# A change to a kernel

A Trainium2 kernel in raw Bass. Each change is traced through the code before it is run; then its result is given, and at the end why.

## The inputs

From the reference program:

~~~python
D_MODEL = 1024
BATCH = 1
SEQ = 256
DEPTH = 2
D_MIX = D_MODEL
GROUP_W = D_MIX // 4
HEAD_DIM = 64
GLA_HEADS = GROUP_W // HEAD_DIM
GLA_GATE_RANK = 16
GLA_GATE_NORMALIZER = 16.0
GLA_CHUNK = 64
FOX_HEADS = GROUP_W // HEAD_DIM
FOX_BLOCK = 128
SSM_HEADS = GROUP_W // HEAD_DIM
SSM_HEAD_DIM = HEAD_DIM
SSM_GROUPS = 2
SSM_STATE = 128
SSM_CONV = 4
SSM_CHUNK = 128
SSM_XBC = GROUP_W + 2 * SSM_GROUPS * SSM_STATE
SC_GROUPS = 4
SC_CONV = 3
D_FF = 2816
EPS = 1e-6
GLA_COLS = 4 * GROUP_W + GLA_GATE_RANK
FOX_COLS = 3 * GROUP_W + FOX_HEADS
SSM_COLS = GROUP_W + SSM_XBC + SSM_HEADS
SC_COLS = 3 * GROUP_W
IN_COLS = GLA_COLS + FOX_COLS + SSM_COLS + SC_COLS
NSA_HEADS = 8
NSA_KV_HEADS = 2
NSA_GROUP = NSA_HEADS // NSA_KV_HEADS
MOBA_HEADS = 8
MIX_WIDTH = (NSA_HEADS + MOBA_HEADS) * HEAD_DIM
ROT_DIM = HEAD_DIM // 4
ROPE_THETA = 500000.0
CMP_LEN = 32
CMP_STRIDE = 16
CMP_HIDDEN = 256
SLC_BLOCK = 64
SLC_TOPN = 16
WINDOW = 512
MOBA_BLOCK = 256
MOBA_TOPK = 3
def setup_inputs(seed=0):
    out = dict(first_inputs(seed))
    for name, value in second_inputs(seed + 1).items():
        if name != "x":
            out[name + "_2"] = value
    return out
def setup_inputs(seed=0):
    import zlib
    import numpy as np
    out = dict(_drawn_inputs(seed))
    spreads = {}
    factors = {'ffn1_norm': 3.231,
     'gla_b_gate': 3.86,
     'gla_norm': 8.0,
     'fox_b_forget': 2.673,
     'fox_q_norm': 6.02,
     'fox_k_norm': 7.46,
     'fox_out_norm': 4.628,
     'ssm_conv_b': 3.214,
     'ssm_norm': 4.972,
     'sc_out_norm': 5.037,
     'ffn2_norm': 5.89,
     'norm_ffn1_2': 8.0,
     'norm_mix_2': 8.0,
     'pos_ck_2': 8.0,
     'pos_cv_2': 18.985,
     'norm_ffn2_2': 8.0,
     'norm_final_2': 7.847}
    for name, (base, spread) in spreads.items():
        noise = np.random.default_rng([zlib.crc32(name.encode()), seed]).standard_normal(out[name].shape)
        drawn = base * np.exp(spread * noise) if base else spread * noise
        out[name] = jnp.asarray(drawn.astype(out[name].dtype))
    for name, factor in factors.items():
        out[name] = (out[name] * factor).astype(out[name].dtype)
    return out
~~~

## The kernel

This version passes the check below. Parts that the changes do not touch are left out, as marked.

~~~python
from contextlib import ExitStack
import numpy as np
import concourse.bass as bass
from concourse import mybir
F32 = mybir.dt.float32
F32R = mybir.dt.float32r
I32 = mybir.dt.int32
ALU = mybir.AluOpType
ACT = mybir.ActivationFunctionType
AX = mybir.AxisListType.X
P = 128
SEQ, D, FF, DEPTH = 256, 1024, 2816, 2
NT = SEQ // P
KD = D // P
GW, HD, H = 256, 64, 4
# ... lines 16 to 19 left out
RING = 6
AHEAD = 4
STEPS = FF // P
FFN_SLOTS = 3 * STEPS
# ... lines 24 to 33 left out
NCMP = 15
NCT = 16
# ... lines 36 to 47 left out
    for name, width in fields:
# ... lines 49 to 53 left out
PAR1, PAR1_W = columns([("convw", 24), ("convb", 6), ("scw", 6), ("skip", 4), ("rbias", 1), ("ralog", 1), ("gbg", 2),
                        ("fqg", HD), ("fkg", HD), ("gup", GW), ("ygain", D)])
PAR2, PAR2_W = columns([("posk", NCT), ("posv", NCT), ("ck2", 4 * HD), ("cv2", 2 * HD)])
class Turns:
    def __init__(self):
        self.of, self.count, self.fulls = {}, [0] * 8, [0] * 8
    def add(self, name, bank, by_slot=None, times=1):
        self.of[name] = (bank, self.count[bank], self.fulls[bank], by_slot)
# ... lines 62 to 81 stand in the diff
            t.add(("wo", T, half), 4 + 2 * T + half, by_slot=end if (T, half) == (NT - 1, 1) else None)
def attention_turns(t, units, s_banks, pt_banks, o_bank):
    for u in range(units + 2):
# ... lines 85 to 99 left out
    for name, bank in (("ssd_xs", 5), ("ssd_b", 6), ("rowsT", 7), ("gla_kend", 4), ("ssd_sc", 3), ("ssd_seg0", 0),
                       ("ssd_seg1", 1), ("ssd_seg2", 2), ("ssd_seg3", 7), ("gla_att0", 5), ("gla_att1", 6), ("gla_kv", 2), ("fox_q", 7), ("fox_k", 4),
                       ("ssd_st", 3), ("ssd_y", 0), ("ssd_yoff", 1), ("gla_o", 5), ("sc_t", 6)):
# ... lines 103 to 119 left out
    for name, bank in (("kc", 4), ("vc", 5), ("cmp_s", 6), ("cmp_pt", 7), ("cmp_o0", 4), ("cmp_o1", 5)):
# ... lines 121 to 127 left out
class Layer:
    def __init__(self, l, blk):
        self.l, self.blk = l, blk
        self.turns = TURNS2 if blk else TURNS1
        pos = positions(MIX2 if blk else MIX1)
# ... lines 133 to 138 stand in the diff
        b, k, _, _ = self.turns.of[name]
        return b, self.l * self.turns.count[b] + (self.blk * DEPTH * TURNS1.count[b] + k)
    def fulls(self, name):
        b, _, k, _ = self.turns.of[name]
        return self.l * self.turns.fulls[b] + (self.blk * DEPTH * TURNS1.fulls[b] + k)
    def raw_use(self, n):
        place = self.pos[n] % RING
        per = [sum(p % RING == place for p in positions(m)) for m in (MIX1, MIX2)]
        return place, self.l * per[self.blk] + (self.blk * DEPTH * per[0] + sum(p % RING == place for p in self.pos[:n]))
    def before(self, n):
        p = self.pos[n] - RING
# ... lines 150 to 156 stand in the diff
        def sem(name):
            return ctx.enter_context(nc.semaphore(name))
        raw = sb("raw", [P, RING, SLOT])
        whi = sb("whi", [P, RING, SLOT], F32R)
        wlo = sb("wlo", [P, RING, SLOT], F32R)
        x = sb("x", [P, NT, D])
# ... lines 163 to 173 stand in the diff
        mix = sb("mix", [P, MIX_W])
        bank = [ctx.enter_context(nc.psum_tensor(f"bank{b}", [P, 512], F32)) for b in range(8)]
        def c_(name):
# ... lines 177 to 181 left out
        ident = c_("ident")
# ... lines 183 to 213 left out
        s_x, s_con, s_par, s_gain, s_out = sem("x_loaded"), sem("con_loaded"), sem("par_loaded"), sem("gain_loaded"), sem("out_stored")
        s_raw = [sem(f"raw_loaded{i}") for i in range(RING)]
        hi_done = sem("hi_done")
        split_done = sem("split_done")
        slot_used = sem("slot_used")
        bank_full = [sem(f"bank_full{b}") for b in range(8)]
# ... lines 220 to 227 stand in the diff
        sm_max = sem("sm_max")
        events = {}
        def ev(name):
            if name not in events:
                events[name] = sem(name)
            return events[name]
        def wait_full(eng, L, name):
            b, _, _, by_slot = L.turns.of[name]
            if by_slot is None:
                eng.wait_ge(bank_full[b], L.fulls(name) + 1)
            else:
                eng.wait_ge(slot_used, L.slot0 + (by_slot + 1 + RING))
        def wait_drained(eng, L, name):
            b, k = L.bank(name)
            eng.wait_ge(bank_read[b], k + 2)
        def claim(pe, L, name):
# ... lines 244 to 249 stand in the diff
            ins.then_inc(bank_full[L.bank(name)[0]], 1)
        def drained(L, name, ins):
            ins.then_inc(bank_read[L.bank(name)[0]], 1)
        class Own:
            def __init__(self, eng, done, L):
                self.eng, self.done, self.L, self.n = eng, done, L, 0
            def step(self, ins):
                self.n += 1
                ins.then_inc(self.done, 1)
            def wait(self):
                self.eng.wait_ge(self.done, self.L.chain0 + self.n)
            def link(self, ins):
                self.step(ins)
                self.wait()
            def close(self):
                assert self.n <= CHAIN, self.n
                self.eng.sem_inc(self.done, CHAIN - self.n)
        def raw_of(m):
            if m in (Q0, Q1):
# ... lines 269 to 276 stand in the diff
            def snap(value):
                return value if isinstance(value, int) else sp.snap(value)
            def load(L, n, i=0):
                place, uses = L.raw_use(n)
                slot = snap(L.slot0 + n + RING * i)
# ... lines 282 to 316 stand in the diff
                layer(l, 1)
# ... lines 318 to 337 stand in the diff
                    mm = pe.matmul(out, lo, thi[:, k, :], start=False, stop=(k == KD - 1))
                mm.then_inc(slot_used, 1)
            def tm_pair(L, n, out):
                wait_slot(L, n + 1)
                for T in range(NT):
                    for k in range(KD):
# ... lines 344 to 350 left out
                        if T == NT - 1 and k % 4 == 3:
                            mm.then_inc(slot_used, 1)
            def acc_slot(L, n, ahi, alo, acc, first, last, i=0):
# ... lines 354 to 364 stand in the diff
                        pe.matmul(o, alo[:, T * P:(T + 1) * P], hi, start=False, stop=False)
                        mm = pe.matmul(o, ahi[:, T * P:(T + 1) * P], lo, start=False, stop=last)
# ... lines 367 to 385 stand in the diff
                accs = lambda T, half: ("acc", f, T, half)
# ... lines 387 to 399 stand in the diff
                    gate_up(5, 0, i + 1, i)
                    down(7, 1, i)
                    gate_up(8, 1, i + 1, i)
                    down(10, 2, i)
                down(FFN_SLOTS - 1, STEPS - 1, last=True)
            def project_out(L, first_slot):
                if L.blk:
# ... lines 407 to 418 stand in the diff
                    if u < units:
                        out = claim(pe, L, ("s", u))
# ... lines 421 to 439 left out
            def first_mixer(L):
                lrT = m1("lrT", SEQ)
                for m in range(IP1):
                    out = claim(pe, L, ("ip", m))
                    n = FFN_SLOTS + 2 * m
# ... lines 445 to 451 stand in the diff
                        wait_drained(pe, L, ("ip", ROWS))
                        pe.wait_ge(s_par, 16 * L.deep + 16)
# ... lines 454 to 589 left out
            def second_mixer(L):
# ... lines 591 to 594 left out
                for m in range(IP2 + 1):
# ... lines 596 to 599 left out
                    elif m == GATES:
                        wait_slot(L, n)
                        r = L.pos[n] % RING
                        for T in range(NT):
                            for k in range(KD):
# ... lines 605 to 607 left out
                                pe.matmul(o, ahi, hi, start=(k == 0), stop=False)
                                pe.matmul(o, alo, hi, start=False, stop=False)
# ... lines 610 to 616 stand in the diff
                for c in range(2):
                    out = claim(pe, L, ("hid", c))
                    pe.wait_ge(ev(f"blk_ready{c}"), L.one)
                    for s in range(CMP_SLOTS):
# ... lines 621 to 623 left out
                        for k in range(8):
                            step = (s % 2) * 8 + k
# ... lines 626 to 630 left out
                        mm.then_inc(slot_used, 1)
                pe.wait_ge(s_par, 16 * L.deep + 16)
# ... lines 633 to 684 left out
                attention(L, UNITS, scores, values, lambda s: m2("P", 768)[:, s * 384:(s + 1) * 384],
                          lambda s: m2("pt", 768)[:, s * 384:(s + 1) * 384])
# ... lines 687 to 692 stand in the diff
                    norm(L, 0)
                    ffn(L, 0)
# ... lines 695 to 699 left out
        def _(act):
            def split_hi(L, n, i=0):
                place, uses = L.raw_use(n)
# ... lines 703 to 747 stand in the diff
                S, pr = psum(L, ("s", u)), probs[:, s * 384:(s + 1) * 384]
                nc.scalar.activation(pr[:, 0:P], S[:, 0:P], ACT.Exp, scale=scale, bias=nm[:, 2 * s:2 * s + 1], accum_out=rows[:, u:u + 1])
                drained(L, ("s", u), nc.scalar.activation(pr[:, P:3 * P], S[:, P:3 * P], ACT.Exp, scale=scale,
                                                          bias=nm[:, 2 * s + 1:2 * s + 2], accum_out=rows[:, units + u:units + u + 1]))
            def first_mixer(L, own):
# ... lines 753 to 756 left out
                act.wait_ge(s_par, 16 * L.deep + 16)
                for m in range(IP1):
# ... lines 759 to 761 left out
                    if m <= XBC2:
                        drained(L, ("ip", m), nc.scalar.copy(xbcu[:, 2 * m:2 * m + 2, 3:3 + SEQ], out[:].rearrange("p (t n) -> p t n", t=2)))
                    elif m in (ZG, GG):
                        drained(L, ("ip", m), nc.scalar.activation(m1("siluz" if m == ZG else "silug", 512), out[:], ACT.Silu))
                    elif m in keep:
                        if m == GV:
                            nc.scalar.copy(m1("avs", 256)[0:HD, :], out[HD:2 * HD, 0:GW])
                        drained(L, ("ip", m), nc.scalar.copy(keep[m], out[:]))
                    for n in (2 * m + 4, 2 * m + 5):
                        split_hi(L, FFN_SLOTS + n)
                    if 1 <= m <= 3:
                        act.wait_ge(ev(f"conv{m - 1}"), L.one)
                        for t in (2 * m - 2, 2 * m - 1):
                            ins = nc.scalar.activation(xbcs[:, t, :], xbcs[:, t, :], ACT.Silu, bias=p1("convb")[:, t:t + 1])
                        ins.then_inc(ev(f"xbc_act{m - 1}"), 1)
# ... lines 777 to 792 left out
                    if m == FK:
# ... lines 794 to 797 left out
                        nc.scalar.activation(gd, gd, ACT.Exp, scale=1.0 / 16).then_inc(ev("gla_exp"), 1)
                def take(name, dst, src, func=None):
                    wait_full(act, L, name)
                    drained(L, name, nc.scalar.activation(dst, src, func) if func else nc.scalar.copy(dst, src))
# ... lines 802 to 806 left out
                drained(L, "gla_kend", nc.scalar.copy(kendT[0:HD, 2, :], kend[0:HD, GW:2 * GW]))
# ... lines 808 to 813 left out
                for name, c in (("gla_o", 0), ("sc_t", 3 * GW)):
                    take(name, xs[:, :, c:c + GW], psum(L, name)[:].rearrange("p (t n) -> p t n", t=NT))
                for u in range(H):
# ... lines 817 to 823 stand in the diff
                nc.scalar.preload_act_table_set("exp_and_others")
                kx = m2("kx", 1024).rearrange("p (c g n) -> p c g n", c=2, g=2)
                keep = {VSW: m2("vsw", 512), MV0: m2("mv", 1024)[:, 0:512], MV1: m2("mv", 1024)[:, 512:1024]}
                for m in range(IP2 + 1):
                    out = psum(L, ("ip", m))
                    wait_full(act, L, ("ip", m))
                    if m == KVC:
                        src = out[:].rearrange("p (c n) -> p c n", c=2)
                        for g in range(2):
                            nc.scalar.copy(kx[0:HD, :, g, :], src[HD * g:HD * g + HD, :, :])
                            ins = nc.scalar.copy(kx[HD:P, :, g, 0:SEQ - 1], src[HD * g:HD * g + HD, :, 1:SEQ])
                        drained(L, ("ip", m), ins)
                    elif m in ROPED:
                        if m in (MQ1, MK0, MK1):
                            wait_drained(act, L, ("rot", {MQ1: KSW, MK0: MQ0, MK1: MQ1}[m]))
                        drained(L, ("ip", m), nc.scalar.copy(raw_of(m), out[:]))
                    elif m == GATES:
                        drained(L, ("ip", m), nc.scalar.activation(m2("gex", 64), out[:, 0:64], ACT.Exp, scale=-1.0))
                    else:
                        drained(L, ("ip", m), nc.scalar.copy(keep[m], out[:]))
                    for n in (2 * m + 4, 2 * m + 5) if m != GATES else (2 * m + 4,):
                        split_hi(L, FFN_SLOTS + n)
                for c in range(2):
                    act.wait_ge(ev(f"blk{c}"), L.one)
                    nc.scalar.copy(hhi[:, c * 480:(c + 1) * 480], m2("blk", 960)[:, c * 480:(c + 1) * 480]).then_inc(ev(f"blk_hi{c}"), 1)
# ... lines 849 to 851 left out
                for c in range(2):
                    act.wait_ge(ev(f"gelu_in{c}"), L.one)
                    nc.scalar.activation(m2("he", 64), m2("hu", 64), ACT.Exp, scale=-2.0 * (2.0 / np.pi) ** 0.5).then_inc(ev(f"gelu_e{c}"), 1)
# ... lines 855 to 857 left out
                nc.scalar.activation(m2("cs", 256), m2("cs", 256), ACT.Exp, scale=SCALE).then_inc(ev("cmp_exp"), 1)
                wait_full(act, L, "cmp_pt")
                drained(L, "cmp_pt", nc.scalar.copy(m2("cpT", 256), psum(L, "cmp_pt")[:, 0:256]))
# ... lines 861 to 863 left out
            act.wait_ge(s_x, 16)
            for n in range(AHEAD):
                split_hi(Layer(0, 0), n)
            for blk, mixer in enumerate((first_mixer, second_mixer)):
                with act.Fori(0, DEPTH) as l:
# ... lines 869 to 872 left out
                    norm(L, 1)
                    mixer(L, own)
# ... lines 875 to 941 stand in the diff
                wait_full(dve, L, ("s", u))
                S = psum(L, ("s", u))
                own.step(dve.tensor_reduce(mx[:, 2 * s:2 * s + 1], S[:, 0:P], AX, ALU.max))
                own.link(dve.tensor_reduce(mx[:, 2 * s + 1:2 * s + 2], S[:, P:3 * P], AX, ALU.max))
                dve.tensor_scalar(nm[:, 2 * s:2 * s + 2], mx[:, 2 * s:2 * s + 2], -scale, None, ALU.mult).then_inc(sm_max, 1)
            def keep_turned(L, u, pt):
                wait_full(dve, L, ("pt", u))
# ... lines 949 to 955 stand in the diff
            def bc(ap, shape):
                return ap.to_broadcast(shape)
            def convolve(own, dst, src, weights, taps):
                for k in range(taps):
                    for t, d in enumerate(dst):
                        s, w = src[t][:, k:k + SEQ], weights[:, t * taps + k:t * taps + k + 1]
                        if k == 0:
                            ins = dve.tensor_scalar(d, s, w, None, ALU.mult)
                        else:
                            ins = dve.scalar_tensor_tensor(d, s, w, d, ALU.mult, ALU.add)
# ... lines 966 to 970 left out
            def first_mixer(L, own):
# ... lines 972 to 980 left out
                dve.wait_ge(s_par, 16 * L.deep + 16)
                for m in range(IP1):
                    if m == ROWS:
                        wait_full(dve, L, ("ip", ROWS))
                        dve.tensor_copy(m1("lrT", SEQ)[0:16, :], rows_bank[0:16, 0:SEQ])
                        drained(L, ("ip", ROWS), dve.tensor_scalar(ru, rows_bank[:, SEQ:2 * SEQ], p1("rbias"), sel[:, 0:1], ALU.add, ALU.mult))
                    if m == DV:
# ... lines 988 to 990 left out
                        drained(L, ("ip", DV), dve.tensor_tensor(dcu[:, :, 2:2 + SEQ], m1("dc", 512).rearrange("p (t n) -> p t n", t=2),
# ... lines 992 to 1002 left out
                    if m == GQ:
# ... lines 1004 to 1017 left out
                        for i, name in enumerate(("FR", "DL", "DR")):
                            ins = dve.tensor_scalar(m1(name, SEQ), rcs, sel[:, 1 + 2 * i:2 + 2 * i], sel[:, 2 + 2 * i:3 + 2 * i], ALU.mult, ALU.add)
# ... lines 1020 to 1041 left out
                    if m == FV:
# ... lines 1043 to 1047 left out
                        rstd = inverse_root(own, stat[:, 160:176], 16, HD)
# ... lines 1049 to 1150 left out
            def second_mixer(L, own):
# ... lines 1152 to 1191 left out
                    dve.tensor_tensor(hlo[:, c * 480:(c + 1) * 480], m2("blk", 960)[:, c * 480:(c + 1) * 480],
                                      hhi[:, c * 480:(c + 1) * 480].bitcast(F32), ALU.subtract).then_inc(ev(f"blk_ready{c}"), 1)
# ... lines 1194 to 1198 left out
                for c in range(2):
# ... lines 1200 to 1213 left out
                    else:
                        for t in range(2):
# ... lines 1216 to 1218 left out
                            ins = dve.tensor_tensor(dst, a, b, ALU.mult)
# ... lines 1220 to 1234 left out
                drained(L, "cmp_s", dve.tensor_tensor(cs.rearrange("p (g n) -> p g n", n=16), s3, bc(cmx.unsqueeze(2), [P, 16, 16]), ALU.subtract))
# ... lines 1236 to 1246 left out
                for T in range(NT):
                    wait_full(dve, L, f"cmp_o{T}")
                    drained(L, f"cmp_o{T}", dve.tensor_tensor(
# ... lines 1250 to 1254 left out
                for u in range(UNITS + 3):
# ... lines 1256 to 1259 left out
                    if u >= 3 and (u - 3) % 4 == 3:
# ... lines 1261 to 1268 left out
                        for T in range(NT):
                            dst = t4[:, T] if kind < 2 else y4[:, T, 8 + h0:12 + h0, :]
                            ins = dve.tensor_tensor(dst, o4[:, T], bc(fac[:, T, :].unsqueeze(2), [P, 4, HD]), ALU.mult)
                        drained(L, ("o", q), ins)
                        if kind < 2:
                            wait_drained(dve, L, ("o", q))
                            yp = xs[:, :, h0 * HD:(h0 + 4) * HD]
                            own.step(dve.tensor_tensor(yp, yp, otmp.rearrange("p (t n) -> p t n", t=NT), ALU.add))
# ... lines 1277 to 1283 stand in the diff
            dve.wait_ge(s_x, 16)
            for n in range(AHEAD):
                split_lo(Layer(0, 0), n)
            for blk, mixer in enumerate((first_mixer, second_mixer)):
                with dve.Fori(0, DEPTH) as l:
# ... lines 1289 to 1292 left out
                    norm(L, own, 1)
                    mixer(L, own)
                    norm(L, own, 2)
# ... lines 1296 to 1302 stand in the diff
        con[:, CON[name][0]:CON[name][1]] = value
    p, c = np.arange(P)[:, None], np.arange(P)[None, :]
# ... lines 1305 to 1315 left out
        for row, factor, shift in picks:
# ... lines 1317 to 1322 left out
    n, T = np.arange(16)[None, None, None, :], np.arange(NT)[None, :, None, None]
# ... lines 1324 to 1327 left out
    cos, sin, turn = np.ones((P, SEQ), np.float32), np.zeros((P, SEQ), np.float32), np.zeros((P, P), np.float32)
# ... lines 1329 to 1376 left out
def second_mixer_slots(w_in, w_ck1, w_cv1, w_out):
# ... lines 1378 to 1388 left out
    for w in (w_ck1, w_cv1):
        for s in range(CMP_SLOTS):
            t, half = s // 2, s % 2
# ... lines 1392 to 1406 left out
def replicated(row):
    return np.broadcast_to(row, (P,) + row.shape)
def first_parameters(a, l):
    par = np.zeros((P, PAR1_W), np.float32)
# ... lines 1411 to 1429 left out
def second_parameters(a, l):
    par = np.zeros((P, PAR2_W), np.float32)
    for name, source in (("posk", "pos_ck_2"), ("posv", "pos_cv_2")):
# ... lines 1433 to 1436 left out
    return par
def kernel(**inputs):
    import concourse.bacc as bacc
# ... lines 1440 to 1450 stand in the diff
    }
    nc = bacc.Bacc("TRN2", target_bir_lowering=False, num_devices=1)
    args = [nc.dram_tensor(f"in_{name}_dram", array.shape, F32, kind="ExternalInput").ap() for name, array in arrays.items()]
    out_d = nc.dram_tensor("out_0_dram", (P, NT, D), F32, kind="ExternalOutput").ap()
# ... lines 1455 to 1457 left out
~~~

## The check

Each version is built for the chip and then run in the instruction-level simulator with its race detector on. The run must end, and the outputs must be finite and agree with the reference within bounds. A version can fail by a data race, a semaphore race, a deadlock, NaN or inf, wrong values, a read of memory that it has not written, or a refusal by the build. The simulator fills memory that was never written with NaN and refuses most reads of bytes that still belong to an earlier tile.

## Change 1, to the kernel above

~~~diff
--- before.py
+++ after.py
@@ -62,20 +62,19 @@
         self.count[bank] += times
         self.fulls[bank] += by_slot is None
 def norm_turns(t, w):
-    for T in range(NT):
-        for j in range(2):
-            t.add(("norm", w, T, j), 2 * T + j)
+    for j in range(KD // 2):
+        t.add(("norm", w, j), j)
 def ffn_turns(t, f, mixer):
     for s in range(2):
         t.add(("gu", f, s), s, by_slot=-1, times=STEPS // 2)
+    t.add(("R", f), 2)
     end = FFN_SLOTS - 1 + f * (FFN_SLOTS + mixer)
     for T in range(NT):
         for half in range(2):
             t.add(("acc", f, T, half), 4 + 2 * T + half, by_slot=end if (T, half) == (NT - 1, 1) else None)
 def out_turns(t, mixer):
-    for T in range(NT):
-        for j in range(2):
-            t.add(("yT", T, j), 2 * T + j)
+    for j in range(KD // 2):
+        t.add(("yT", j), j)
     end = FFN_SLOTS + mixer - 1
     for T in range(NT):
         for half in range(2):
@@ -133,6 +132,7 @@
         self.pos = pos + [pos[-1] + 1 + n for n in range(AHEAD)]
         self.one = l + 1
         self.deep = l + blk * DEPTH
+        self.each = self.deep + 1
         self.slot0 = l * (LAYER2 if blk else LAYER1) + blk * DEPTH * LAYER1
         self.chain0 = self.deep * CHAIN
     def bank(self, name):
@@ -150,7 +150,7 @@
         while p >= 0 and p not in self.pos:
             p -= RING
         return self.pos.index(p) if p >= 0 else p
-def build(nc, x_d, w_d, gain_d, par1_d, par2_d, con_d, out_d):
+def build(nc, x_d, w_d, gain_d, last_gain_d, par1_d, par2_d, con_d, out_d):
     with ExitStack() as ctx:
         def sb(name, shape, dt=F32):
             return ctx.enter_context(nc.sbuf_tensor(name, shape, dt))
@@ -163,11 +163,13 @@
         xs = sb("xs", [P, NT, D])
         thi = sb("thi", [P, KD, SEQ], F32R)
         tlo = sb("tlo", [P, KD, SEQ], F32R)
-        gain = sb("gain", [P, D])
+        gain = sb("gain", [P, 3 * KD])
+        ones = sb("ones", [P, P])
+        diag = sb("diag", [P, SEQ])
+        root = sb("root", [P, SEQ])
         par = sb("par", [P, max(PAR1_W, PAR2_W)])
         con = sb("con", [P, CON_W])
-        sg = sb("sg", [P, 2, SEQ])
-        hf = sb("hf", [P, 2, SEQ])
+        gu = sb("gu", [P, 2, 2, SEQ])
         hhi = sb("hhi", [P, 2 * NCT * 2 * NCMP], F32R)
         hlo = sb("hlo", [P, 2 * NCT * 2 * NCMP], F32R)
         stat = sb("stat", [P, 256])
@@ -220,8 +222,10 @@
         bank_read = [sem(f"bank_read{b}") for b in range(8)]
         sq_done = sem("sq_done")
         xs_ready = sem("xs_ready")
+        ones_set = sem("ones_set")
         thi_done = sem("thi_done")
         sg_done = sem("sg_done")
+        hf_done = sem("hf_done")
         hhi_done = sem("hhi_done")
         h_ready = sem("h_ready")
         act_own, dve_own = sem("act_own"), sem("dve_own")
@@ -244,6 +248,14 @@
             b, k = L.bank(name)
             pe.wait_ge(bank_read[b], k + 1)
             return bank[b]
+        def updated(eng, L, w, T, half):
+            if w == 0:
+                b, k = L.bank(("acc", 0, T, half))
+                eng.wait_ge(bank_read[b], k + 1)
+            else:
+                wait_drained(eng, L, ("acc", 0, T, half) if w == 1 else ("wo", T, half))
+        def gain_of(L, w, k):
+            return gain[:, w * KD + k:w * KD + k + 1]
         def psum(L, name):
             return bank[L.bank(name)[0]]
         def full(L, name, ins):
@@ -269,8 +281,6 @@
                 return m2("qraw", 1024)[:, (m - Q0) * 512:(m - Q0 + 1) * 512]
             s = [KSW, MQ0, MQ1, MK0, MK1].index(m) % 2
             return m2("rtmp", 1024)[:, s * 512:(s + 1) * 512]
-        def quarter(j, T):
-            return slice(4 * j, 4 * j + 4), slice(T * P, (T + 1) * P)
         block = ctx.enter_context(nc.Block())
         @block.sync
         def _(sp):
@@ -282,35 +292,33 @@
                 free = snap(L.slot0 + (L.before(n) + 1 + RING) + RING * i)
                 sp.wait_ge(split_done, free)
                 sp.dma_start(raw[:, place, :], w_d[bass.ds(slot, 1)].rearrange("a p n -> (a p) n")).then_inc(s_raw[place], 16)
-            def load_gain(L, w):
-                row = snap(L.deep * 3 + w)
-                used = snap((L.deep * 3 + w) * NT + NT)
-                sp.wait_ge(xs_ready, used)
-                sp.dma_start(gain[:], gain_d[bass.ds(row, 1)].rearrange("a p n -> (a p) n")).then_inc(s_gain, 16)
             def layer(l, blk):
                 L = Layer(l, blk)
                 mixer = MIX2 if blk else MIX1
-                load_gain(L, 0)
                 row = snap(l + 0)
-                done = snap(L.deep * 3 * NT + NT)
-                sp.wait_ge(xs_ready, done)
+                done = snap(L.slot0 + RING)
+                sp.wait_ge(slot_used, done)
                 src, width = (par2_d, PAR2_W) if blk else (par1_d, PAR1_W)
                 sp.dma_start(par[:, 0:width], src[bass.ds(row, 1)].rearrange("a p n -> (a p) n")).then_inc(s_par, 16)
                 with sp.Fori(0, FFN_SLOTS // RING) as i:
                     for n in range(RING):
                         load(L, n, i)
-                load_gain(L, 1)
                 for n in range(FFN_SLOTS, FFN_SLOTS + mixer):
                     load(L, n)
-                load_gain(L, 2)
                 with sp.Fori(0, FFN_SLOTS // RING) as i:
                     for n in range(RING):
                         load(L, FFN_SLOTS + mixer + n, i)
+                row = snap(L.deep + 1)
+                b, k = L.bank(("norm", 2, KD // 2 - 1))
+                used = snap(k + 2)
+                sp.wait_ge(bank_read[b], used)
+                sp.dma_start(gain[:], gain_d[bass.ds(row, 1)].rearrange("a p n -> (a p) n")).then_inc(s_gain, 16)
             def last_uses(last, place):
                 return (sum(p % RING == place for p in positions(MIX1)) + sum(p % RING == place for p in positions(MIX2))) * DEPTH \
                     + sum(p % RING == place for p in last.pos[:TAIL])
             sp.dma_start(x[:], x_d).then_inc(s_x, 16)
             sp.dma_start(con[:], con_d).then_inc(s_con, 16)
+            sp.dma_start(gain[:], gain_d[0]).then_inc(s_gain, 16)
             with sp.Fori(0, DEPTH) as l:
                 layer(l, 0)
             with sp.Fori(0, DEPTH) as l:
@@ -318,20 +326,24 @@
             last = Layer(DEPTH, 1)
             for n in range(TAIL):
                 load(last, n)
-            load_gain(last, 0)
-            sp.wait_ge(xs_ready, 2 * DEPTH * 3 * NT + NT + NT)
+            sp.wait_ge(slot_used, last.slot0 + RING)
+            sp.dma_start(par[:, 0:D], last_gain_d).then_inc(s_par, 16)
+            sp.wait_ge(xs_ready, NT)
             sp.dma_start(out_d, xs[:]).then_inc(s_out, 16)
             sp.wait_ge(s_out, 16)
+            sp.wait_ge(s_gain, 16 * (2 * DEPTH + 1))
             for place in range(RING):
                 sp.wait_ge(s_raw[place], 16 * last_uses(last, place))
         @block.tensor
         def _(pe):
             def wait_slot(L, n, i=0):
                 pe.wait_ge(split_done, L.slot0 + (n + 1 + RING) + RING * i)
-            def fm_tile(L, n, out, i=0):
+            def fm_tile(L, n, out, i=0, fresh=None):
                 wait_slot(L, n, i)
                 r = L.pos[n] % RING
                 for k in range(KD):
+                    if fresh is not None and k % 2 == 0:
+                        wait_drained(pe, L, ("norm", fresh, k // 2))
                     hi, lo = whi[:, r, k * P:(k + 1) * P], wlo[:, r, k * P:(k + 1) * P]
                     pe.matmul(out, hi, thi[:, k, :], start=(k == 0), stop=False)
                     pe.matmul(out, hi, tlo[:, k, :], start=False, stop=False)
@@ -354,11 +366,11 @@
                 wait_slot(L, n, i)
                 r = L.pos[n] % RING
                 if first:
+                    for half in range(2):
+                        for T in range(NT):
+                            claim(pe, L, acc(T, half))
+                for half in range(2):
                     for T in range(NT):
-                        for half in range(2):
-                            claim(pe, L, acc(T, half))
-                for T in range(NT):
-                    for half in range(2):
                         o = psum(L, acc(T, half))[:]
                         hi, lo = whi[:, r, half * 512:(half + 1) * 512], wlo[:, r, half * 512:(half + 1) * 512]
                         pe.matmul(o, ahi[:, T * P:(T + 1) * P], hi, start=first, stop=False)
@@ -367,19 +379,22 @@
                         if last and (T, half) != (NT - 1, 1):
                             full(L, acc(T, half), mm)
                 mm.then_inc(slot_used, 1)
-            def turn_tiles(L, names, source):
-                for j, name in enumerate(names):
-                    out = claim(pe, L, name)
-                    for c in range(4):
-                        mm = pe.transpose(out[:, c * P:(c + 1) * P], source[:, (4 * j + c) * P:(4 * j + c + 1) * P], ident)
-                    full(L, name, mm)
+            def turn_pair(L, name, j, source):
+                out = claim(pe, L, name)
+                for c in range(2):
+                    for T in range(NT):
+                        k = 2 * j + c
+                        mm = pe.transpose(out[:, c * SEQ + T * P:c * SEQ + (T + 1) * P], source[:, T, k * P:(k + 1) * P], ident)
+                full(L, name, mm)
             def norm(L, w):
-                for T in range(NT):
-                    pe.wait_ge(xs_ready, L.deep * (3 * NT) + (w * NT + T + 1 + NT))
-                    turn_tiles(L, [("norm", w, T, j) for j in range(2)], xs[:, T, :])
-                for T in range(NT):
-                    for j in range(2):
-                        wait_drained(pe, L, ("norm", w, T, j))
+                if w == 1:
+                    for T in range(NT):
+                        pe.wait_ge(ev(f"scaled{T}"), L.each)
+                for j in range(KD // 2):
+                    if w != 1 and j % 2 == 0:
+                        for T in range(NT):
+                            updated(pe, L, w, T, j // 2)
+                    turn_pair(L, ("norm", w, j), j, x if w != 1 else xs)
             def ffn(L, f):
                 base = f * (FFN_SLOTS + (MIX2 if L.blk else MIX1))
                 steps0 = (2 * L.deep + f) * STEPS
@@ -387,13 +402,16 @@
                 def gate_up(n, s, turn, i=0):
                     b, k = L.bank(("gu", f, s))
                     pe.wait_ge(bank_read[b], k + turn + 1)
-                    fm_tile(L, base + n, bank[b][:, 0:SEQ], i)
+                    fm_tile(L, base + n, bank[b][:, 0:SEQ], i, fresh=2 * f if n == 0 else None)
                     fm_tile(L, base + n + 1, bank[b][:, SEQ:2 * SEQ], i)
                 def down(n, step, i=0, first=False, last=False):
                     pe.wait_ge(h_ready, steps0 + step + 1 + 2 * i)
                     c = (step % 2) * SEQ
                     acc_slot(L, base + n, hhi[:, c:c + SEQ], hlo[:, c:c + SEQ], accs, first, last, i)
                 gate_up(0, 0, 0)
+                out = claim(pe, L, ("R", f))
+                pe.wait_ge(ev("diag_ready"), 2 * L.deep + f + 1)
+                full(L, ("R", f), pe.matmul(out[:, 0:SEQ], ones[:], diag[:], start=True, stop=True))
                 gate_up(2, 1, 0)
                 down(4, 0, first=True)
                 with pe.Fori(0, STEPS // 2 - 1) as i:
@@ -407,12 +425,11 @@
                     wait_drained(pe, L, ("o", UNITS // 4 - 1))
                 else:
                     pe.wait_ge(ev("y_ready"), L.one)
-                for T in range(NT):
-                    turn_tiles(L, [("yT", T, j) for j in range(2)], xs[:, T, :])
-                for T in range(NT):
-                    for j in range(2):
-                        wait_drained(pe, L, ("yT", T, j))
+                for j in range(KD // 2):
+                    turn_pair(L, ("yT", j), j, xs)
                 for k in range(KD):
+                    if k % 2 == 0:
+                        wait_drained(pe, L, ("yT", k // 2))
                     acc_slot(L, first_slot + k, thi[:, k, :], tlo[:, k, :], lambda T, half: ("wo", T, half), k == 0, k == KD - 1)
             def attention(L, units, scores, values, probs, turned):
                 for u in range(units + 2):
@@ -445,7 +462,7 @@
                     if m in (ZG, GG, FQ, FK, GV, FV):
                         tm_pair(L, n, out)
                     else:
-                        fm_tile(L, n, out[:, 0:SEQ])
+                        fm_tile(L, n, out[:, 0:SEQ], fresh=1 if m == 0 else None)
                         fm_tile(L, n + 1, out[:, SEQ:2 * SEQ])
                     if m == GK:
                         out = claim(pe, L, "gla_z")
@@ -610,7 +627,7 @@
                                 mm = pe.matmul(o, ahi, lo, start=False, stop=(k == KD - 1))
                         mm.then_inc(slot_used, 1)
                     else:
-                        fm_tile(L, n, out[:, 0:SEQ])
+                        fm_tile(L, n, out[:, 0:SEQ], fresh=1 if m == 0 else None)
                         fm_tile(L, n + 1, out[:, SEQ:2 * SEQ])
                     if m - 1 in ROPED:
                         rotate(m - 1)
@@ -687,6 +704,8 @@
                 project_out(L, FFN_SLOTS + 2 * IP2 + 1 + 2 * CMP_SLOTS)
             pe.sem_inc(slot_used, RING)
             pe.wait_ge(s_con, 16)
+            pe.wait_ge(s_x, 16)
+            pe.wait_ge(ones_set, 1)
             for blk, mixer in enumerate((first_mixer, second_mixer)):
                 with pe.Fori(0, DEPTH) as l:
                     L = Layer(l, blk)
@@ -703,45 +722,53 @@
                 act.wait_ge(s_raw[place], 16 * uses + 16 * i + 16)
                 act.wait_ge(slot_used, L.slot0 + (L.before(n) + 1 + RING) + RING * i)
                 nc.scalar.copy(whi[:, place, :], raw[:, place, :]).then_inc(hi_done, 1)
-            def quarters(L, q, name):
+            def squares(L, w, half):
                 for T in range(NT):
-                    for j in range(2):
-                        wait_full(act, L, name(T, j))
-                        k, t = quarter(j, T)
-                        nc.scalar.copy(thi[:, k, t], psum(L, name(T, j))[:].rearrange("p (k n) -> p k n", k=4)).then_inc(thi_done, 1)
-            def squares(L, w):
-                for T in range(NT):
-                    for half in range(2):
-                        if w == 0:
-                            b, k = L.bank(("acc", 0, T, half))
-                            act.wait_ge(bank_read[b], k + 1)
-                        else:
-                            wait_drained(act, L, ("acc", 0, T, half) if w == 1 else ("wo", T, half))
-                    nc.scalar.activation(xs[:, T, :], x[:, T, :], ACT.Square, accum_out=stat[:, P + T:P + T + 1]).then_inc(sq_done, 1)
+                    updated(act, L, w, T, half)
+                    h = slice(half * 512, half * 512 + 512)
+                    c = P + NT * half + T
+                    nc.scalar.activation(xs[:, T, h], x[:, T, h], ACT.Square, accum_out=stat[:, c:c + 1]).then_inc(sq_done, 1)
             def norm(L, w):
-                squares(L, w)
-                quarters(L, (0, 1, 3)[w], lambda T, j: ("norm", w, T, j))
+                act.wait_ge(s_gain, 16 * L.deep + 16)
+                squares(L, w, 0)
+                if w == 1:
+                    squares(L, w, 1)
+                    for n in range(FFN_SLOTS + 1, FFN_SLOTS + AHEAD):
+                        split_hi(L, n)
+                    act.wait_ge(ev("root_ready"), L.each)
+                    nc.scalar.activation(xs[:, 1, :], x[:, 1, :], ACT.Copy, scale=stat[:, 33:34]).then_inc(ev("scaled1"), 1)
+                for j in range(KD // 2):
+                    wait_full(act, L, ("norm", w, j))
+                    for c in range(2):
+                        k = 2 * j + c
+                        nc.scalar.activation(thi[:, k, :], psum(L, ("norm", w, j))[:, c * SEQ:(c + 1) * SEQ], ACT.Copy,
+                                             scale=gain_of(L, w, k)).then_inc(thi_done, 1)
+                if w != 1:
+                    squares(L, w, 1)
             def ffn(L, f):
                 base = f * (FFN_SLOTS + (MIX2 if L.blk else MIX1))
+                steps0 = (2 * L.deep + f) * STEPS
                 nc.scalar.preload_act_table_set("silu_and_others")
-                def step(s, turn, n, up, i=0, last=False):
+                def step(s, j, turn, n, i=0, last=False):
                     c = s * SEQ
                     b, k = L.bank(("gu", f, s))
-                    act.wait_ge(slot_used, L.slot0 + (base + up + 1 + RING) + RING * i)
-                    nc.scalar.activation(sg[:, s, :], bank[b][:, 0:SEQ], ACT.Silu).then_inc(sg_done, 1)
+                    act.wait_ge(bank_read[b], k + turn + 2)
+                    nc.scalar.activation(gu[:, s, 0, :], gu[:, s, 0, :], ACT.Silu).then_inc(sg_done, 1)
                     if not last:
                         split_hi(L, base + n, i)
-                    act.wait_ge(bank_read[b], k + turn + 2)
-                    nc.scalar.copy(hhi[:, c:c + SEQ], hf[:, s, :]).then_inc(hhi_done, 1)
-                    for m in range(0 if last else 1, 3):
+                    act.wait_ge(hf_done, steps0 + (j + 1) + 2 * i)
+                    nc.scalar.copy(hhi[:, c:c + SEQ], gu[:, s, 1, :]).then_inc(hhi_done, 1)
+                    for m in (1, 2) if not last else ():
                         split_hi(L, base + n + m, i)
-                step(0, 0, 4, 1)
-                step(1, 0, 7, 3)
+                wait_full(act, L, ("R", f))
+                drained(L, ("R", f), nc.scalar.copy(root[:], psum(L, ("R", f))[:, 0:SEQ]))
+                step(0, 0, 0, 4)
+                step(1, 1, 0, 7)
                 with act.Fori(0, STEPS // 2 - 2) as i:
-                    step(0, i + 1, 10, 6, i)
-                    step(1, i + 1, 13, 9, i)
+                    step(0, 2, i + 1, 10, i)
+                    step(1, 3, i + 1, 13, i)
                 for s in range(2):
-                    step(s, STEPS // 2 - 1, 3 * (STEPS - 2 + s) + 4, 3 * (STEPS - 2 + s), last=(s == 1))
+                    step(s, STEPS - 2 + s, STEPS // 2 - 1, 3 * (STEPS - 2 + s) + 4, last=(s == 1 and f == 0))
             def exps(L, u, scale, rows, units, probs, per_layer, nm):
                 s = u % 2
                 act.wait_ge(sm_max, L.blk * DEPTH * H + L.l * per_layer + (u + 1))
@@ -817,7 +844,9 @@
                     exps(L, u, 1.0, m1("rowsum", 8), H, m1("P", 768), H, m1("nm", 4))
                 finish(L, FFN_SLOTS + MIX1)
             def finish(L, end):
-                quarters(L, 2, lambda T, j: ("yT", T, j))
+                for j in range(KD // 2):
+                    wait_full(act, L, ("yT", j))
+                    nc.scalar.copy(thi[:, 2 * j:2 * j + 2, :], psum(L, ("yT", j))[:].rearrange("p (k n) -> p k n", k=2)).then_inc(thi_done, 1)
                 for n in range(end - 4, end + AHEAD):
                     split_hi(L, n)
             def second_mixer(L, own):
@@ -875,67 +904,92 @@
                     norm(L, 2)
                     ffn(L, 1)
                     own.close()
-            squares(Layer(DEPTH, 1), 0)
+            for half in range(2):
+                squares(Layer(DEPTH, 1), 0, half)
         @block.vector
         def _(dve):
             def split_lo(L, n, i=0):
                 place, _ = L.raw_use(n)
                 dve.wait_ge(hi_done, L.slot0 + (n + 1) + RING * i)
                 dve.tensor_tensor(wlo[:, place, :], raw[:, place, :], whi[:, place, :].bitcast(F32), ALU.subtract).then_inc(split_done, 1)
-            def quarters(L, q, name):
-                for T in range(NT):
-                    for j in range(2):
-                        k, t = quarter(j, T)
-                        dve.wait_ge(thi_done, 16 * L.deep + (4 * q + 2 * T + j + 1))
-                        drained(L, name(T, j), dve.tensor_tensor(tlo[:, k, t], psum(L, name(T, j))[:].rearrange("p (k n) -> p k n", k=4),
-                                                                 thi[:, k, t].bitcast(F32), ALU.subtract))
-            def inverse_root(own, sums, n, count):
+            def inverse_root(own, sums, n, count, ready=None):
                 v, y, t, vh = (stat[:, 32 * i:32 * i + n] for i in range(4))
                 own.link(dve.tensor_scalar(v, sums, 1.0 / count, EPS, ALU.mult, ALU.add))
                 own.step(dve.tensor_scalar(vh, v, -0.5, None, ALU.mult))
                 own.link(dve.tensor_scalar(t.bitcast(I32), v.bitcast(I32), 1, None, ALU.logical_shift_right))
                 own.link(dve.tensor_scalar(y.bitcast(I32), t.bitcast(I32), -1.0, float(0x5f3759df), ALU.mult, ALU.add))
-                for _ in range(3):
+                for step in range(3):
                     own.link(dve.tensor_tensor(t, y, y, ALU.mult))
                     own.link(dve.tensor_tensor(t, t, vh, ALU.mult))
-                    own.link(dve.scalar_tensor_tensor(y, t, 1.5, y, ALU.add, ALU.mult))
+                    ins = dve.scalar_tensor_tensor(y, t, 1.5, y, ALU.add, ALU.mult)
+                    if step == 2 and ready is not None:
+                        ins.then_inc(ready, 1)
+                        dve.wait_ge(ready, own.L.each)
+                    else:
+                        own.link(ins)
                 return y
-            def scale_x(L, own, w):
-                dve.wait_ge(sq_done, L.deep * (3 * NT) + (w * NT + NT))
-                rstd = inverse_root(own, stat[:, P:P + NT], NT, D)
-                dve.wait_ge(s_gain, L.deep * 48 + (16 * w + 16))
-                for T in range(NT):
-                    dve.scalar_tensor_tensor(xs[:, T, :], x[:, T, :], rstd[:, T:T + 1], gain[:], ALU.mult, ALU.mult).then_inc(xs_ready, 1)
+            def roots(L, own, w, ready=None):
+                dve.wait_ge(sq_done, L.deep * (6 * NT) + (w + 1) * 2 * NT)
+                sums = stat[:, P:P + NT]
+                own.link(dve.tensor_tensor(sums, sums, stat[:, P + NT:P + 2 * NT], ALU.add))
+                return inverse_root(own, sums, NT, D, ready)
+            def remainders(L, w):
+                for j in range(KD // 2):
+                    for c in range(2):
+                        k = 2 * j + c
+                        dve.wait_ge(thi_done, 28 * L.deep + ((0, 8, 20)[w] + k + 1))
+                        ins = dve.scalar_tensor_tensor(tlo[:, k, :], psum(L, ("norm", w, j))[:, c * SEQ:(c + 1) * SEQ], gain_of(L, w, k),
+                                                       thi[:, k, :].bitcast(F32), ALU.mult, ALU.subtract)
+                    drained(L, ("norm", w, j), ins)
             def norm(L, own, w):
-                scale_x(L, own, w)
-                quarters(L, (0, 1, 3)[w], lambda T, j: ("norm", w, T, j))
+                if w == 1:
+                    rstd = roots(L, own, w, ev("root_ready"))
+                    dve.tensor_scalar(xs[:, 0, :], x[:, 0, :], rstd[:, 0:1], None, ALU.mult).then_inc(ev("scaled0"), 1)
+                    remainders(L, w)
+                    for n in range(FFN_SLOTS + 1, FFN_SLOTS + AHEAD):
+                        split_lo(L, n)
+                else:
+                    remainders(L, w)
+                    rstd = roots(L, own, w)
+                    for T in range(NT):
+                        ins = dve.tensor_scalar(diag[:, T * P:(T + 1) * P], ident, rstd[:, T:T + 1], None, ALU.mult)
+                    ins.then_inc(ev("diag_ready"), 1)
             def add_to_x(L, name, factor):
-                for T in range(NT):
-                    for half in range(2):
+                for half in range(2):
+                    for T in range(NT):
                         wait_full(dve, L, name(T, half))
                         part = x[:, T, half * 512:(half + 1) * 512]
                         drained(L, name(T, half), dve.scalar_tensor_tensor(part, psum(L, name(T, half))[:], factor, part, ALU.mult, ALU.add))
             def ffn(L, f):
                 base = f * (FFN_SLOTS + (MIX2 if L.blk else MIX1))
                 steps0 = (2 * L.deep + f) * STEPS
-                def step(s, j, n, i=0, last=False):
+                def step(s, j, n, up, i=0, last=False):
                     c = s * SEQ
                     b = L.bank(("gu", f, s))[0]
-                    dve.wait_ge(sg_done, steps0 + (j + 1) + 2 * i)
-                    dve.tensor_tensor(hf[:, s, :], sg[:, s, :], bank[b][:, SEQ:2 * SEQ], ALU.mult).then_inc(bank_read[b], 1)
+                    dve.wait_ge(slot_used, L.slot0 + (base + up + 1 + RING) + RING * i)
+                    dve.tensor_tensor(gu[:, s], bank[b][:].rearrange("p (c n) -> p c n", c=2), root[:].unsqueeze(1).to_broadcast([P, 2, SEQ]),
+                                      ALU.mult).then_inc(bank_read[b], 1)
                     if not last:
                         split_lo(L, base + n, i)
+                    dve.wait_ge(sg_done, steps0 + (j + 1) + 2 * i)
+                    dve.tensor_tensor(gu[:, s, 1, :], gu[:, s, 0, :], gu[:, s, 1, :], ALU.mult).then_inc(hf_done, 1)
+                    for m in (1, 2) if not last else ():
+                        if m == 2:
+                            remainder(s, j, c, i)
+                        split_lo(L, base + n + m, i)
+                    if last:
+                        remainder(s, j, c, i)
+                def remainder(s, j, c, i):
                     dve.wait_ge(hhi_done, steps0 + (j + 1) + 2 * i)
-                    dve.tensor_tensor(hlo[:, c:c + SEQ], hf[:, s, :], hhi[:, c:c + SEQ].bitcast(F32), ALU.subtract).then_inc(h_ready, 1)
-                    for m in range(0 if last else 1, 3):
-                        split_lo(L, base + n + m, i)
-                step(0, 0, 4)
-                step(1, 1, 7)
+                    dve.tensor_tensor(hlo[:, c:c + SEQ], gu[:, s, 1, :], hhi[:, c:c + SEQ].bitcast(F32), ALU.subtract).then_inc(h_ready, 1)
+                wait_drained(dve, L, ("R", f))
+                step(0, 0, 4, 1)
+                step(1, 1, 7, 3)
                 with dve.Fori(0, STEPS // 2 - 2) as i:
-                    step(0, 2, 10, i)
-                    step(1, 3, 13, i)
+                    step(0, 2, 10, 6, i)
+                    step(1, 3, 13, 9, i)
                 for s in range(2):
-                    step(s, STEPS - 2 + s, 3 * (STEPS - 2 + s) + 4, last=(s == 1))
+                    step(s, STEPS - 2 + s, 3 * (STEPS - 2 + s) + 4, 3 * (STEPS - 2 + s), last=(s == 1 and f == 0))
                 add_to_x(L, lambda T, half: ("acc", f, T, half), 0.5)
             def maxima(L, own, u, scale, mx, nm):
                 s = u % 2
@@ -949,7 +1003,11 @@
                 s = u % 2
                 drained(L, ("pt", u), dve.tensor_copy(pt[:, s * 384:(s + 1) * 384], psum(L, ("pt", u))[:, 0:384]))
             def finish(L, end):
-                quarters(L, 2, lambda T, j: ("yT", T, j))
+                for j in range(KD // 2):
+                    pair = slice(2 * j, 2 * j + 2)
+                    dve.wait_ge(thi_done, 28 * L.deep + (16 + j + 1))
+                    drained(L, ("yT", j), dve.tensor_tensor(tlo[:, pair, :], psum(L, ("yT", j))[:].rearrange("p (k n) -> p k n", k=2),
+                                                            thi[:, pair, :].bitcast(F32), ALU.subtract))
                 for n in range(end - 4, end + AHEAD):
                     split_lo(L, n)
                 add_to_x(L, lambda T, half: ("wo", T, half), 1.0)
@@ -1277,7 +1335,7 @@
                             own.wait()
                 finish(L, FFN_SLOTS + MIX2)
             dve.sem_inc(split_done, RING)
-            dve.sem_inc(xs_ready, NT)
+            dve.memset(ones[:], 1.0).then_inc(ones_set, 1)
             for b in range(8):
                 dve.sem_inc(bank_read[b], 1)
             dve.wait_ge(s_con, 16)
@@ -1296,7 +1354,10 @@
                     ffn(L, 1)
                     own.close()
             last = Layer(DEPTH, 1)
-            scale_x(last, Own(dve, dve_own, last), 0)
+            rstd = roots(last, Own(dve, dve_own, last), 0)
+            dve.wait_ge(s_par, 16 * 2 * DEPTH + 16)
+            for T in range(NT):
+                dve.scalar_tensor_tensor(xs[:, T, :], x[:, T, :], rstd[:, T:T + 1], par[:, 0:D], ALU.mult, ALU.mult).then_inc(xs_ready, 1)
 def constants():
     con = np.zeros((P, CON_W), np.float32)
     def put(name, value):
@@ -1440,11 +1501,13 @@
     from concourse.bass_utils import run_bass_kernel_spmd
     a = {name: np.asarray(value) for name, value in inputs.items()}
     gains = [a[n][l] for l in range(DEPTH) for n in ("ffn1_norm", "mix_norm", "ffn2_norm")]
-    gains += [a[n][l] for l in range(DEPTH) for n in ("norm_ffn1_2", "norm_mix_2", "norm_ffn2_2")] + [a["norm_final_2"]]
+    gains += [a[n][l] for l in range(DEPTH) for n in ("norm_ffn1_2", "norm_mix_2", "norm_ffn2_2")]
     arrays = {
         "x": np.ascontiguousarray(a["x"][0].reshape(NT, P, D).transpose(1, 0, 2)),
         "w": stream(a),
-        "gain": np.stack([replicated(g) for g in gains]),
+        "gain": np.concatenate([np.stack(gains).reshape(2 * DEPTH, 3 * KD, P).transpose(0, 2, 1),
+                                np.zeros((1, P, 3 * KD), np.float32)]),
+        "last_gain": np.ascontiguousarray(replicated(a["norm_final_2"])),
         "par1": np.stack([first_parameters(a, l) for l in range(DEPTH)]),
         "par2": np.stack([second_parameters(a, l) for l in range(DEPTH)]),
         "con": constants(),
~~~

### Trace

1. Hunks in order.
   - Turn tables: `norm` and `yT` get four turns on banks 0 to 3, and `("R", f)` goes on bank 2.
   - `Layer.each` is added, and `build` takes `last_gain_d`.
   - Buffers: `gain` becomes [P, 24]. `ones`, `diag`, `root` and `gu` are new; `sg` and `hf` go.
   - Semaphores: `ones_set` and `hf_done` are new, as are the events `scaled0/1`, `root_ready` and `diag_ready`.
   - Helpers `updated` and `gain_of` are added, and `quarter` goes.
   - Sync: gain loads shrink to one per layer. The `par` load now waits on `slot_used`, and the tail changes.
   - Tensor: `fm_tile(fresh=)`, half-major accumulation, `turn_pair`, the new `norm`, the R matmul, and `ones` waits.
   - Scalar: half-row `squares`, new `norm`, `ffn` steps and `finish`.
   - Vector: `roots`, `remainders`, `norm`, `ffn` and `finish`; the final scaling uses `par`.
   - Host: the gain array is reshaped.

2. Gain array. There are 12 rows, reshaped to (4, 24, 128) and transposed to (4, 128, 24). Column `w*8+k`, partition p is gain w at feature 128k+p, which is what `gain_of` reads. One zero row makes five, and the last layer asks for row `L.deep + 1` = 4. That is in bounds.

3. Gain reload. It waits for `bank_read[3]` at k+2 of `("norm", 2, 3)`. The last VectorE read precedes that increment, and the ScalarE reads precede it through `thi_done`. ScalarE waits for `16 * L.deep + 16`, that is 16, 32, 48, 64; one initial load and one per layer supply 16, 32, 48, 64 and 80. Counts agree.

4. Counts. `sq_done` rises by 2 per half, 4 per norm and 12 per layer; the wait is `L.deep * (6 * NT) + (w + 1) * 2 * NT`, giving 4, 8, 12. `thi_done` rises 8, 8, 4, 8 = 28, with offsets 0, 8, 16, 20 for norm 0, norm 1, `yT` and norm 2. Both match.

5. Are the transposes of x early? `updated` is called for halves 0 and 1 before j = 0 and j = 2, and half h covers k = 4h to 4h+3, which is j = 2h and 2h+1. For w = 1, PE waits for both `scaled` events. `xs` is written by Square first, and VectorE waits for `sq_done` before `scaled0`. Nothing is read too early.

6. R. PE runs `gate_up(0, 0, 0)`, then claims bank 2, whose earlier turn is norm j = 2. It waits for `diag_ready` at 2·deep+f+1; norms 0 and 2 increment once each, giving 1 and 2 in layer 0. All-ones times the diagonal matrix gives the root of each token on every partition. `ones` is set before `ones_set`. ScalarE copies it to `root`, and VectorE waits with `wait_drained`. The algebra holds, since the gain sits in `thi`/`tlo` and the root multiplies gate and up before Silu.

7. `gu` reuse. Step 0: VectorE writes `gu[:, 0]`, and ScalarE waits for `bank_read` k+2 before Silu. VectorE waits for `sg_done`, and ScalarE waits for `hf_done` before the copy to `hhi`. The remainder waits for `hhi_done`. Step 2 overwrites after slot 6 is used. PE issued down 0 (slot 4) before slots 5 and 6, and the Trainium skill states that matmuls complete in program order, so `hhi` is free. The `up` values 1, 3, 6, 9, then 60 and 63 match gate-up slots 0 and 1 in step 0 and 3j-1 and 3j from step 1 on.

8. Split schedule. Step j splits slots 3j+4, 3j+5, 3j+6. Four slots are split ahead. Step 0 gives 4, 5, 6. Step 20 gives 64, 65, 66. With FFN_SLOTS = 66, slot 66 lies past the FFN. For f = 0 it is the first mixer slot, whose load follows the FFN loads with no added SP wait. Slots 67 to 69 are then split in norm 1 by `range(FFN_SLOTS + 1, FFN_SLOTS + AHEAD)` on both engines. f = 0 closes.

9. For f = 1, `base+66` is slot 0 of the next layer, and step 21 splits its slots 1 to 3. Who loads slot 0? For every layer but the last, only the next `layer(...)` call of SP, since `load` fetches `L.slot0 + n`. Before its loads that call now has
   `done = snap(L.slot0 + RING)` and `sp.wait_ge(slot_used, done)`.
   Layer 0 passes: slot0 = 0, and `pe.sem_inc(slot_used, RING)` supplies 6.

10. For the second layer, what does the wait ask? LAYER1's definition is not printed. Still, the last slot of a layer is `FFN_SLOTS - 1 + FFN_SLOTS + mixer`, and slot indices address the weight stream continuously, so the next slot0 is that plus one. `wait_full` for the last accumulator waits for `slot0 + by_slot + 1 + RING`, the same number. SP therefore waits until PE has finished the last down, `down(FFN_SLOTS - 1, STEPS - 1, last=True)`, of layer 0.

11. Can that down finish without slot 66? It waits for `h_ready` at steps0+22, which is step 21's remainder. ScalarE in step 20 (s = 0, `last` false) does `split_hi` of 64, the `hhi` copy, then `split_hi` of 65 and 66. The last has `act.wait_ge(s_raw[place], 16 * uses + 16)`, where `uses` counts every earlier load into that place, so only the unissued DMA can meet it. ScalarE stops there, before step 21's Silu.

12. VectorE in step 20: m = 2 runs `remainder`, then `split_lo` of 66, which waits for `hi_done` at slot 66. It stops as well, before step 21's multiply. PE uses slot 64 and then waits for `h_ready` for step 21. `slot_used` stays one short, at slot0+RING-1.

13. The cycle: SP waits for PE's slot 65, PE for VectorE's step 21, VectorE for ScalarE's split of slot 66, and ScalarE for SP's load of that slot. The removed wait, `xs_ready` at `L.deep * 3 * NT + NT`, was met once norm 2 had been scaled, well before the FFN's end, so it closed no such cycle. Can another increment free it? `slot_used` is raised only by PE, which is in order. None.

14. Remaining places. Each of norm 0 and norm 2 adds one chain step, while norm 1 adds one and drops one. CHAIN's value is left out, so `assert self.n <= CHAIN` cannot be checked. The final `par` load and `xs_ready` at NT are consistent but are not reached.

15. Weighing. The buffers and counts followed up to layer 0's second FFN close. The wait cycle at its step 20 does not depend on timing, and it is met at the first layer boundary. The unseen CHAIN is only a possibility. The forecast is a hang.

Verdict before the run: it deadlocks (chance of passing: 3 in 100).

### Result

The version failed with a data race.

~~~text
PsumBankConflict: PSUM bank conflict (core 0): DVE READ(bank0) and the earlier Activation READ(bank0) both use PSUM bank 0, partitions 0-31, and nothing orders them: the earlier instruction is Activation instruction #8 and engine DVE is only synchronized with Activation instructions through #7.
Prior Instruction I-5541 : ACT Activation out=[dt.float32r@thi_set+256:[[2048, 128], [1, 256]]] in=[dt.float32@bank0_set+256:[[512, 128], [1, 256]], 0, dt.float32@gain_set+1:[[24, 128], [1, 1]], 0] func=ActivationFunctionType.Copy  update:S[thi_done]++1
Current Instruction I-7607 : DVE TensorScalarPtr wait:S[thi_done]>=R[DVE_tmp_7604] out=[dt.float32r@tlo_set:[[2048, 128], [1, 256]]] in=[dt.float32@bank0_set:[[512, 128], [1, 256]], dt.float32@gain_set:[[24, 128], [1, 1]], dt.float32@thi_set:[[2048, 128], [1, 256]]] op0=AluOpType.mult reverse0=False op1=AluOpType.subtract reverse1=False apply_transpose=False is_tensor_scalar_addr=False is_scalar_tensor_tensor=True is_tensor_tensor_scan=False negate_second_output=False 
~~~

## Trying a fix

The message's current instruction is VectorE's `remainders` at j = 0, c = 0, reading bank0 columns 0 to 255 with `gain_set`; the prior one is ScalarE's c = 1 `activation`, on `bank0_set+256` with `gain_set+1`. Change 1 let VectorE wait only for `k + 1`, so it starts after ScalarE's first read, while the second still reads the same bank. Disjoint columns do not separate a bank's partitions. Both `thi_done` increments of pair j are needed before either VectorE read: `2 * j + 2`. `yT` has one ScalarE read per bank and needs nothing. Steps 9 to 13 also hold a second fault: the par load's wait for `L.slot0 + RING`. It can go, because SP has already waited for the previous layer's last norm 2 drain, which follows every mixer use of `par`.

~~~diff
--- before.py
+++ after.py
@@ -297,6 +297,4 @@
                 mixer = MIX2 if blk else MIX1
                 row = snap(l + 0)
-                done = snap(L.slot0 + RING)
-                sp.wait_ge(slot_used, done)
                 src, width = (par2_d, PAR2_W) if blk else (par1_d, PAR1_W)
                 sp.dma_start(par[:, 0:width], src[bass.ds(row, 1)].rearrange("a p n -> (a p) n")).then_inc(s_par, 16)
@@ -936,7 +934,7 @@
             def remainders(L, w):
                 for j in range(KD // 2):
+                    dve.wait_ge(thi_done, 28 * L.deep + ((0, 8, 20)[w] + 2 * j + 2))
                     for c in range(2):
                         k = 2 * j + c
-                        dve.wait_ge(thi_done, 28 * L.deep + ((0, 8, 20)[w] + k + 1))
                         ins = dve.scalar_tensor_tensor(tlo[:, k, :], psum(L, ("norm", w, j))[:, c * SEQ:(c + 1) * SEQ], gain_of(L, w, k),
                                                        thi[:, k, :].bitcast(F32), ALU.mult, ALU.subtract)
~~~

Each pair's VectorE reads now follow both ScalarE reads of that bank, and ScalarE moves on to another bank. `thi_done` totals stay 28 a layer. Without the `slot_used` wait, SP can load the next layer's slot 0 during the second FFN, so the cycle of step 13 opens. The first layer's `par` has no earlier reader, and later loads follow the norm 2 drain. Left-out uses of `stat` and the unrun later layers remain the risk. Chance of passing: 78 in 100.

The patched version passed the check.

The run confirms that the two hunks together pass the check, though the patched version was not run on a chip. The wait for `2 * j + 2` cures the conflict. It gives up the overlap of VectorE's c = 0 read with ScalarE's c = 1 read of one bank, an overlap that was the fault. No run tested the `par` hunk alone, so the pass does not show that the hang was real. The removal also rests on lines left out: most uses of `par` in the mixers are not printed, and that they come before norm 2 is taken from the order of the calls.

## Why change 1 failed

The deciding rule is in the message, and the Trainium skill's PSUM page agrees: two different engines on one bank × quadrant collide, reads against reads included. A chip would be exposed too: overlapping reads raise `PSUM_COLLISION` and mostly return wrong data. Before the change one ScalarE copy read the whole bank, and `2 * T + j + 1` waited for exactly that copy.

The trace in hindsight. Step 4's sums hold, but it stopped short. It matched the `thi_done` totals 8, 8, 4, 8 and the offsets, wrote "Both match", and did not ask which ScalarE reads of the same bank lay beyond each wait. It took right totals for enough order. Setting `k + 1` = 1 beside `psum(L, ("norm", w, j))[:, c * SEQ:(c + 1) * SEQ]` in ScalarE's c loop would have shown a second bank0 read still outstanding. Step 15's claim that the buffers and counts close up to the second FFN is therefore too wide, because the race stands in the first norm.

The hang of steps 9 to 13 recounts correctly, with the slot number of the second layer inferred as in step 10, since `LAYER1` is not printed: step 20 needs slot 66, whose load sits behind `sp.wait_ge(slot_used, done)`, and PE is one slot short of it. No run shows it, since the conflict came first and the patched version drops that wait.

To carry over. When one PSUM evacuation is split into several instructions that each raise a semaphore, check that every access by another engine to the same bank × quadrant is ordered before or after each of them, even where both only read and the columns are disjoint. Here VectorE needs the results of those reads, and letting its first read wait for the last of them gives that order.
